# A change to a kernel

A Trainium2 kernel in Tile for eight cores. Each change is traced through the code before it is run; then its result is given, and at the end why.

## The inputs

From the reference program:

~~~python
D_MODEL = 2048
BATCH = 1
SEQ = 256
DEPTH = 1
CHUNK = 64
Q_BLOCK = 128
ATTN_WIDTH = D_MODEL // 2
ATTN_HEAD_DIM = 128
ATTN_HEADS = ATTN_WIDTH // ATTN_HEAD_DIM
CONV_CH = D_MODEL // 4
DW_CONV_LEN = 31
LRU_WIDTH = D_MODEL // 4
LRU_BLOCKS = 4
LRU_BLOCK_DIM = LRU_WIDTH // LRU_BLOCKS
LRU_CONV_LEN = 4
LRU_C = 8.0
MIX_WIDTH = ATTN_WIDTH + CONV_CH + LRU_WIDTH
IN_COLS = 3 * ATTN_WIDTH + 2 * CONV_CH + 2 * LRU_WIDTH
SPLITS = [ATTN_WIDTH, 2 * ATTN_WIDTH, 3 * ATTN_WIDTH,
          3 * ATTN_WIDTH + CONV_CH, 3 * ATTN_WIDTH + 2 * CONV_CH,
          3 * ATTN_WIDTH + 2 * CONV_CH + LRU_WIDTH]
D_FF = -(-8 * D_MODEL // (3 * 256)) * 256
EPS = 1e-6
kernel_name = "hybrid_stickbreak_conformer_rglru_block"
_first_inputs = setup_float32
_narrow_inputs = setup_float32
~~~

The reference program's inputs, by name, type and shape, before any split over the cores:

~~~text
x: bfloat16 [1, 256, 2048]
w_in: bfloat16 [1, 2048, 5120]
w_out: bfloat16 [1, 2048, 2048]
g_pre_mix: bfloat16 [1, 2048]
g_post_mix: bfloat16 [1, 2048]
g_pre_ffn: bfloat16 [1, 2048]
g_post_ffn: bfloat16 [1, 2048]
g_attn_grp: bfloat16 [1, 1024]
g_conv_grp: bfloat16 [1, 512]
g_lru_grp: bfloat16 [1, 512]
dw_conv_w: bfloat16 [1, 31, 512]
dw_conv_b: bfloat16 [1, 512]
conv_ln_g: bfloat16 [1, 512]
conv_ln_b: bfloat16 [1, 512]
lru_conv_w: bfloat16 [1, 4, 512]
lru_conv_b: bfloat16 [1, 512]
lru_w_a: bfloat16 [1, 4, 128, 128]
lru_b_a: bfloat16 [1, 512]
lru_w_i: bfloat16 [1, 4, 128, 128]
lru_b_i: bfloat16 [1, 512]
lru_lambda: bfloat16 [1, 512]
w_gate: bfloat16 [1, 2048, 5632]
w_up: bfloat16 [1, 2048, 5632]
w_down: bfloat16 [1, 5632, 2048]
~~~

## The kernel

This version passes the check below.

~~~python
import contextlib
import numpy as np
import ml_dtypes
import concourse.bass as bass
from concourse import mybir
BF = mybir.dt.bfloat16
F32 = mybir.dt.float32
AF = mybir.ActivationFunctionType
OP = mybir.AluOpType
ET = mybir.EngineType
AX = mybir.AxisListType
CORES = ("core_a", "core_b", "hbm")
ALL = [list(range(8))]
EPS = 1e-6
def input_shard_spec():
    return {
        "w_gate": (None, None, CORES),
        "w_up": (None, None, CORES),
        "w_down": (None, CORES, None),
        "w_out": (None, None, CORES),
    }
def _consts():
    p = np.arange(128)
    negtri = -(p[:, None] >= p[None, :]).astype(np.float32)
    negmask = np.where(p[:, None] >= p[None, :], -1e30, 0.0)
    early = np.concatenate([negtri, negmask, 0 * negmask, negmask], axis=1)
    big = np.zeros((128, 136))
    big[p, (p % 16) * 8 + 7] = 1.0
    esel = np.zeros((128, 128))
    for cb in range(8):
        esel[cb, :] = (p % 8 == cb)
    late = np.concatenate([esel, big], axis=1)
    return early.astype(ml_dtypes.bfloat16), late.astype(ml_dtypes.bfloat16)
def _consts32():
    p = np.arange(128)
    grp = (p[:, None] // 8 == p[None, :] // 8).astype(np.float32)
    selc = np.zeros((8, 128), np.float32)
    selc[0:4, :] = 1.0 / 512
    return grp, selc
def kernel(tc, ins, outs):
    nc = tc.nc
    V, S, G, PE = nc.vector, nc.scalar, nc.gpsimd, nc.tensor
    x = ins["x"]
    out = outs[0]
    iddram = nc.inline_tensor(np.eye(128).astype(ml_dtypes.bfloat16), name="kc_id")
    c_early, c_late = _consts()
    c_grp, c_selc = _consts32()
    edram = nc.inline_tensor(c_early, name="kc_early")
    ldram = nc.inline_tensor(c_late, name="kc_late")
    gdram = nc.inline_tensor(c_grp, name="kc_grp")
    sdram = nc.inline_tensor(c_selc, name="kc_selc")
    rdram = nc.inline_tensor(np.repeat((np.arange(8) >= 4).astype(np.float32)[:, None], 128, 1), name="kc_role")
    def after(d, *earlier):
        for e in earlier:
            tc.add_manual_dep(d.ins, e.ins.name,
                              mybir.DependencyInfo(mybir.DependencyClass.Sync, mybir.DependencyReason.DATA), reason="dma order")
        return d
    with tc.sbuf_pool(name="per", bufs=1) as per, tc.psum_pool(name="misc", bufs=1) as misc, \
            tc.manual_schedule(engines={ET.PE, ET.Activation, ET.DVE, ET.SP}):
        def T(shape, dt, name):
            return per.tile(shape, dt, name=name)
        def MM(shape, dt, name):
            return misc.tile(shape, dt, name=name, tag="mm", bufs=2)
        def small(name, w=1, dt=F32):
            return T([128, w], dt, name)
        early = contextlib.ExitStack()
        e1 = early.enter_context(tc.sbuf_pool(name="e1", bufs=1))
        def E1(shape, dt, name):
            return e1.tile(shape, dt, name=name)
        S.preload_act_table_set("natural_log_exp_and_others")
        zt = T([128, 512], BF, "zt")
        V.memset(zt[:], 0.0)
        ones32_t = T([128, 128], F32, "ones32")
        V.memset(ones32_t[:], 1.0)
        ones32 = ones32_t[:]
        negones32_t = E1([128, 128], F32, "negones32")
        V.memset(negones32_t[:], -1.0)
        ones_t = T([128, 128], BF, "ones")
        V.memset(ones_t[:], 1.0)
        ones = ones_t[:]
        xa = [E1([128, 2048], BF, f"xa{h}") for h in range(2)]
        xd = []
        ident_t = T([128, 128], BF, "ident")
        ident = ident_t[:]
        prm = T([16, 128], BF, "prm")
        prt = T([36, 128], BF, "prt")
        prb = T([27, 128], BF, "prb")
        for h in range(2):
            for c in range(2):
                xd.append(nc.sync.dma_start(out=xa[h][:, c * 1024:(c + 1) * 1024], in_=x[0, h * 128:(h + 1) * 128, c * 1024:(c + 1) * 1024]))
        nc.scalar.dma_start(out=ident, in_=iddram[:, :])
        nc.scalar.dma_start(out=prm[:], in_=ins["g_pre_mix"][0].rearrange("(k p) -> k p", p=128))
        pid = nc.partition_id()
        blk = pid & 3
        flag = T([128, 1], F32, "flag")
        nc.scalar.dma_start(out=flag[:], in_=rdram[bass.ds(pid, 1), :].rearrange("a (p b) -> (a p) b", b=1))
        nc.scalar.dma_start(out=prt[0:31, :], in_=ins["dw_conv_w"][0, :, bass.ds(blk * 128, 128)])
        nc.scalar.dma_start(out=prt[31:35, :], in_=ins["lru_conv_w"][0, :, bass.ds(blk * 128, 128)])
        nc.scalar.dma_start(out=prt[35:36, :], in_=ins["lru_lambda"][:, bass.ds(blk * 128, 128)])
        col512 = ["g_conv_grp", "g_lru_grp", "dw_conv_b", "lru_conv_b", "conv_ln_g", "conv_ln_b", "lru_b_a", "lru_b_i"]
        for i, n in ((2, "dw_conv_b"), (3, "lru_conv_b"), (6, "lru_b_a"), (7, "lru_b_i")):
            G.dma_start(out=prb[1 + i:2 + i, :], in_=ins[n][:, bass.ds(blk * 128, 128)])
        G.dma_start(out=prb[11:27, :], in_=ins["g_pre_ffn"][0].rearrange("(k p) -> k p", p=128))
        for i, n in ((4, "conv_ln_g"), (5, "conv_ln_b"), (0, "g_conv_grp"), (1, "g_lru_grp")):
            G.dma_start(out=prb[1 + i:2 + i, :], in_=ins[n][:, bass.ds(blk * 128, 128)])
        G.dma_start(out=prb[0:1, :], in_=ins["g_attn_grp"][:, bass.ds(pid * 128, 128)])
        G.dma_start(out=prb[9:11, :], in_=ins["g_pre_ffn"][0, bass.ds(pid * 256, 256)].rearrange("(k p) -> k p", p=128))
        wai = T([128, 2, 128], BF, "wai")
        cbe = E1([128, 512], BF, "cbe")
        cbl = T([128, 264], BF, "cbl")
        grp_t = T([128, 128], F32, "grp")
        selc = T([8, 128], F32, "selc")
        grp = grp_t[:]
        negtri, mask3 = cbe[:, 0:128], cbe[:, 128:512]
        esel, big = cbl[:, 0:128], cbl[:, 128:264]
        win = E1([128, 16, 640], BF, "win")
        wi = ins["w_in"]
        ca = 3072 + (pid & 4) * 256 + blk * 128
        cols = [ca, ca + 512, pid * 128, 1024 + pid * 128, 2048 + pid * 128]
        wind = []
        for i, c0 in enumerate(cols):
            d = nc.sync.dma_start(out=win[:, :, i * 128:(i + 1) * 128],
                                  in_=wi[0, :, bass.ds(c0, 128)].rearrange("(k p) c -> p k c", p=128))
            if i == 1:
                after(d, xd[3])
            elif i > 1:
                after(d, wind[i - 2])
            if i == 3:
                nc.sync.dma_start(out=wai[:, 0, :], in_=ins["lru_w_a"][0, bass.ds(blk, 1)].rearrange("n i o -> (n i) o"))
                nc.sync.dma_start(out=wai[:, 1, :], in_=ins["lru_w_i"][0, bass.ds(blk, 1)].rearrange("n i o -> (n i) o"))
                nc.sync.dma_start(out=cbe[:], in_=edram[:, :])
                nc.sync.dma_start(out=selc[:], in_=sdram[:, :])
            wind.append(d)
        epst = small("epst")
        V.memset(epst[:], EPS)
        def rs(dst, src, n):
            S.activation(dst, src, AF.Ln, scale=1.0 / n, bias=epst[:])
            S.activation(dst, dst, AF.Exp, scale=-0.5)
        lnrow = T([1, 512], F32, "lnrow")
        lnall = T([8, 512], F32, "lnall")
        payf = [T([128, 130], F32, f"pay{h}") for h in range(2)]
        pay = [t[:].bitcast(BF) for t in payf]
        rcvf = [T([128, 8, 130], F32, f"rcv{h}") for h in range(2)]
        rcv = [t[:].bitcast(BF) for t in rcvf]
        pay2f = [T([128, 131], F32, f"pay2{h}") for h in range(2)]
        pay2 = [t[:].bitcast(BF) for t in pay2f]
        rcv2f = [T([128, 8, 131], F32, f"rcv2{h}") for h in range(2)]
        rcv2 = [t[:].bitcast(BF) for t in rcv2f]
        pay3f = [T([128, 129], F32, f"pay3{h}") for h in range(2)]
        pay3 = [t[:].bitcast(BF) for t in pay3f]
        own3f = [T([128, 129], F32, f"own3{h}") for h in range(2)]
        own3 = [t[:].bitcast(BF) for t in own3f]
        PW = ((1024, 1024), (1024, 512, 512))
        rd = [[T([128, w], BF, f"rd{h}{w}{i}") for i, w in enumerate(ws)] for h, ws in enumerate(PW)]
        fall = [T([128, 8, 256], BF, f"fall{h}") for h in range(2)]
        def xchg(stream, items):
            with tc.collective(replica_groups=ALL, shared_outs=[o for o, _, _ in items], sems=len(items), stream=stream) as cc:
                todo = []
                for sem, (o, i, kw) in zip(cc.sems, items):
                    inc = cc.remote_dma_broadcast_einops(o, i, remote_sem=sem, **kw)
                    todo.append((sem, inc, o))
                for sem, inc, o in todo:
                    cc.wait_inc(sem, inc, acquire=[o])
        uT = E1([128, 16, 256], BF, "uT")
        xgT = T([128, 16, 256], BF, "xgT")
        ss = small("ss", 2)
        rx = small("rx", 2)
        prmT = T([128, 16], F32, "prmT")
        prtT = T([128, 36], F32, "prtT")
        prbT = T([128, 27], F32, "prbT")
        wo = T([128, 16, 256], BF, "wo")
        xcol = [E1([128, 256], BF, f"xcol{h}") for h in range(2)]
        xown = [T([128, 256], BF, f"xown{h}") for h in range(2)]
        gpm = T([128, 256], BF, "gpm")
        gpf8 = T([8, 256], BF, "gpf8")
        wgu = T([128, 16, 1408], BF, "wgu")
        wd = T([128, 6, 2048], BF, "wd")
        wq = []
        def wload(d, *gate):
            after(d, *([wq[-3]] if len(wq) >= 3 else []), *gate)
            wq.append(d)
        def wgu_piece(i, *gate):
            q, g = divmod(i, 2)
            wload(nc.sync.dma_start(out=wgu[:, 2 * q:2 * q + 2, g * 704:(g + 1) * 704],
                                    in_=ins[("w_gate", "w_up")[g]][0, q * 256:(q + 1) * 256].rearrange("(k p) c -> p k c", p=128)), *gate)
        with early, tc.psum_pool(name="ps1", bufs=1) as ps1:
            flb = ps1.tile([128, 512], F32, name="flb", tag="flb", bufs=1)
            def fill(n):
                for _ in range(n):
                    PE.matmul(flb[:], lhsT=zt[:, 0:128], rhs=zt[:], start=True, stop=True)
            fill(5)
            def ptr_(dst, src, n):
                pp = MM([128, n], BF, "pp")
                PE.transpose(pp[:], src[:], ident[0:n, 0:n])
                V.tensor_copy(dst[:], pp[:])
            def xtr(h, o):
                tp = ps1.tile([128, 8, 128], BF, name="tp", tag="tr", bufs=2)
                for k in range(8):
                    PE.transpose(tp[:, k, :], xa[h][:, (o * 8 + k) * 128:(o * 8 + k + 1) * 128], ident)
                return tp
            def xev(dst, tp, h, o, gT, g0, act):
                if act:
                    for k in range(8):
                        S.activation(dst[:, o * 8 + k, h * 128:(h + 1) * 128], tp[:, k, :], AF.Copy, scale=gT[:, g0 + o * 8 + k:g0 + o * 8 + k + 1])
                else:
                    V.tensor_tensor(dst[:, o * 8:o * 8 + 8, h * 128:(h + 1) * 128], tp[:],
                                    gT[:, g0 + o * 8:g0 + o * 8 + 8].unsqueeze(2).to_broadcast([128, 8, 128]), OP.mult)
            sqj = fall[1][:].rearrange("p a b -> p (a b)")
            tps = xtr(0, 0)
            ptr_(prmT, prm, 16)
            xev(uT, tps, 0, 0, prmT, 0, False)
            S.activation(sqj, xa[0][:], AF.Square, accum_out=ss[:, 0:1])
            xev(uT, xtr(0, 1), 0, 1, prmT, 0, False)
            xev(uT, xtr(1, 0), 1, 0, prmT, 0, False)
            xev(uT, xtr(1, 1), 1, 1, prmT, 0, False)
            S.activation(sqj, xa[1][:], AF.Square, accum_out=ss[:, 1:2])
            rs(rx[:], ss[:], 2048)
            ptr_(prtT, prt, 36)
            la1, la2, cl = small("la1"), small("la2"), small("cl")
            S.activation(la1[:], prtT[:, 35:36], AF.Abs)
            S.activation(la1[:], la1[:], AF.Exp, scale=-1.0)
            S.activation(la1[:], la1[:], AF.Ln, bias=1.0)
            S.preload_act_table_set("exp_and_others")
            flm = small("flm")
            V.tensor_scalar(flm[:], flag[:], 2.0, -1.0, OP.mult, OP.add)
            nfl = small("nfl")
            V.tensor_scalar(nfl[:], flag[:], -1.0, 1.0, OP.mult, OP.add)
            taps = small("taps", 31)
            dgx = E1([128, 2, 128], F32, "dgx")
            for h in range(2):
                V.tensor_scalar(dgx[:, h, :], ident, rx[:, h:h + 1], None, OP.mult)
            V.tensor_scalar(taps[:], prtT[:, 0:31], nfl[:], None, OP.mult)
            V.scalar_tensor_tensor(taps[:, 27:31], prtT[:, 31:35], flag[:], taps[:, 27:31], OP.mult, OP.add)
            diag = E1([128, 31, 128], BF, "diag")
            def mkdiag(a, b, eng=V):
                for k in range(a, b):
                    eng.tensor_scalar(diag[:, k, :], ident, taps[:, k:k + 1], None, OP.mult)
            mkdiag(24, 31, G)
            mkdiag(0, 8)
            def proj(i, ks=range(16), p=None):
                if p is None:
                    p = ps1.tile([128, 256], F32, name="pj", tag="pj", bufs=2)
                for k in ks:
                    PE.matmul(p[:], lhsT=win[:, k, i * 128:(i + 1) * 128], rhs=uT[:, k, :], start=(k == 0), stop=(k == 15))
                return p
            pa = proj(0)
            prb_ = MM([128, 256], F32, "prb_")
            PE.matmul(prb_[:], lhsT=ones32, rhs=dgx[:].rearrange("p h t -> p (h t)"), start=True, stop=True)
            rb = E1([128, 256], F32, "rb")
            S.activation(rb[:], prb_[:], AF.Copy)
            fill(2)
            aT = E1([128, 256], F32, "aT")
            V.tensor_tensor(aT[:], pa[:], rb[:], OP.mult)
            def col(i):
                return prbT[:, i:i + 1]
            upad = E1([128, 286], BF, "upad")
            V.memset(upad[:, 0:30], 0.0)
            mkdiag(8, 18)
            pb = proj(1)
            bT = E1([128, 256], F32, "bT")
            sg = E1([128, 256], F32, "sg")
            V.tensor_tensor(bT[:], pb[:], rb[:], OP.mult)
            S.activation(sg[:], bT[:], AF.Tanh, scale=0.5)
            tps = [xtr(0, o) for o in range(2)]
            mkdiag(18, 20)
            V.tensor_scalar(sg[:], sg[:], flm[:], 1.0, OP.max, OP.add)
            V.scalar_tensor_tensor(upad[:, 30:286], sg[:], 0.5, aT[:], OP.mult, OP.mult)
            mkdiag(20, 24)
            pc = ps1.tile([128, 256], F32, name="pc", tag="pj", bufs=2)
            def conv(a, b):
                for k in range(a, b):
                    PE.matmul(pc[:], lhsT=diag[:, k, :], rhs=upad[:, k:k + 256], start=(k == 0), stop=(k == 30))
            conv(0, 16)
            ptr_(prbT, prb, 27)
            conv(16, 31)
            def pick(a, b, name, w=1):
                t = small(name + "t", w)
                r = small(name, w)
                V.tensor_scalar(t[:], a, nfl[:], None, OP.mult)
                V.scalar_tensor_tensor(r[:], b, flag[:], t[:], OP.mult, OP.add)
                return r
            b2 = E1([128, 256], F32, "b2")
            S.activation(b2[:], bT[:], AF.Square)
            cbias = pick(col(3), col(4), "cbias")
            V.tensor_scalar(b2[:], b2[:], 0.044715, 1.0, OP.mult, OP.add)
            xev(xgT, tps[0], 0, 0, prbT, 11, False)
            V.tensor_tensor(b2[:], b2[:], bT[:], OP.mult)
            S.activation(b2[:], b2[:], AF.Tanh, scale=0.7978845608028654)
            V.tensor_scalar(la2[:], prtT[:, 35:36], -1.0, 0.0, OP.mult, OP.max)
            V.tensor_tensor(la2[:], la2[:], la1[:], OP.add)
            V.tensor_scalar(cl[:], la2[:], -4.0, None, OP.mult)
            nba = small("nba", 2)
            V.tensor_scalar(nba[:], prbT[:, 7:9], 0.5, None, OP.mult)
            pq = proj(2, range(0, 6))
            y12 = E1([128, 2, 256], BF, "y12")
            y1 = E1([128, 256], F32, "y1")
            V.tensor_scalar(y12[:, 0, :], pc[:], cbias[:], None, OP.add)
            S.activation(y12[:, 1, :], y12[:, 0, :], AF.Square)
            V.tensor_scalar(y1[:], pc[:], cbias[:], None, OP.add)
            pg = MM([128, 2, 256], F32, "pg")
            for g in range(2):
                PE.matmul(pg[:, g, :], lhsT=wai[:, g, :], rhs=y12[:, 0, :], start=True, stop=True)
            pln = MM([1, 512], F32, "pln")
            PE.matmul(pln[:], lhsT=ones[:, 0:1], rhs=y12[:].rearrange("p a t -> p (a t)"), start=True, stop=True)
            lnc = S.activation(lnrow[:], pln[:], AF.Copy)
            xchg("ln", [(lnall[:], lnrow[:], dict(repeat="R p f -> S (R p) f"))])
            for q in range(2):
                wload(nc.sync.dma_start(out=wo[:, 8 * q:8 * q + 8, :], in_=ins["w_out"][0, q * 1024:(q + 1) * 1024].rearrange("(k p) c -> p k c", p=128)), lnc)
            nc.sync.dma_start(out=gpm[:], in_=ins["g_post_mix"][:, bass.ds(pid * 256, 256)].to_broadcast([128, 256]))
            for h in range(2):
                nc.sync.dma_start(out=xcol[h][:], in_=x[0, h * 128:(h + 1) * 128, bass.ds(pid * 256, 256)])
            for i in range(2):
                wgu_piece(i)
            pq = proj(2, range(6, 16), pq)
            rr = E1([128, 2, 256], F32, "rr")
            for g in range(2):
                S.activation(rr[:, g, :], pg[:, g, :], AF.Tanh, scale=0.5, bias=nba[:, g:g + 1])
            la = E1([128, 256], F32, "la")
            V.tensor_scalar(la[:], rr[:, 0, :], cl[:], cl[:], OP.mult, OP.add)
            av = E1([128, 256], F32, "av")
            th = E1([128, 256], F32, "th")
            a2 = E1([128, 256], F32, "a2")
            S.activation(av[:], la[:], AF.Exp)
            S.activation(th[:], la[:], AF.Tanh)
            S.preload_act_table_set("natural_log_exp_and_others")
            S.activation(a2[:], av[:], AF.Square)
            V.scalar_tensor_tensor(b2[:], b2[:], 1.0, bT[:], OP.add, OP.mult)
            negtri32 = E1([128, 128], F32, "negtri32")
            V.tensor_copy(negtri32[:], negtri)
            nlb, m80b = small("nlb"), small("m80b")
            V.tensor_scalar(nlb[:], col(6), -1.0, None, OP.mult)
            V.tensor_scalar(m80b[:], col(6), -1.0, -42.0, OP.mult, OP.add)
            gaux = pick(col(1), col(2), "gaux")
            qT = E1([128, 256], BF, "qT")
            V.tensor_tensor(qT[:], pq[:], rb[:], OP.mult)
            V.scalar_tensor_tensor(a2[:], a2[:], 1.0, th[:], OP.add, OP.mult)
            V.tensor_scalar(a2[:], a2[:], -1.0, 1e-18, OP.mult, OP.max)
            pk = proj(3, range(0, 8))
            pbc = MM([128, 512], F32, "pbc")
            PE.matmul(pbc[:], lhsT=selc[:], rhs=lnall[:], start=True, stop=True)
            pk = proj(3, range(8, 16), pk)
            msq, ec = la, th
            var = E1([128, 256], F32, "var")
            yc = E1([128, 256], F32, "yc")
            S.activation(msq[:], pbc[:, 0:256], AF.Square)
            V.tensor_tensor(yc[:], y1[:], pbc[:, 0:256], OP.subtract)
            V.tensor_tensor(var[:], pbc[:, 256:512], msq[:], OP.subtract)
            V.tensor_scalar(var[:], var[:], 0.0, None, OP.max)
            S.activation(var[:], var[:], AF.Ln, bias=epst[:])
            S.activation(var[:], var[:], AF.Exp, scale=-0.5)
            S.activation(a2[:], a2[:], AF.Ln)
            S.activation(a2[:], a2[:], AF.Exp, scale=0.5)
            kT = E1([128, 256], BF, "kT")
            V.scalar_tensor_tensor(rr[:, 1, :], rr[:, 1, :], 1.0, y1[:], OP.add, OP.mult)
            V.scalar_tensor_tensor(kT[:], pk[:], 128.0 ** -0.5, rb[:], OP.mult, OP.mult)
            V.tensor_tensor(yc[:], yc[:], var[:], OP.mult)
            V.tensor_scalar(ec[:], yc[:], col(5), m80b[:], OP.mult, OP.max)
            S.activation(ec[:], ec[:], AF.Exp, scale=-1.0, bias=nlb[:])
            V.tensor_tensor(a2[:], a2[:], rr[:, 1, :], OP.mult)
            pv = ps1.tile([128, 256], F32, name="pv", tag="pj", bufs=2)
            vv = E1([128, 256], BF, "vv")
            def vproj(h, ks):
                for k in ks:
                    PE.matmul(pv[:, h * 128:(h + 1) * 128], lhsT=uT[:, k, h * 128:(h + 1) * 128], rhs=win[:, k, 512:640],
                              start=(k == 0), stop=(k == 15), skip_group_check=True)
            def vevict(h):
                V.tensor_scalar(vv[:, h * 128:(h + 1) * 128], pv[:, h * 128:(h + 1) * 128], rx[:, h:h + 1], None, OP.mult)
            z = ps1.tile([128, 512], F32, name="z", tag="z", bufs=1)
            ab = E1([128, 384], F32, "ab")
            sp = E1([128, 384], F32, "sp")
            wT = E1([128, 384], BF, "wT")
            PE.matmul(z[:, 0:384], lhsT=ident, rhs=mask3, start=True, stop=True)
            vproj(0, range(0, 6))
            PE.matmul(z[:, 0:256], lhsT=kT[:, 0:128], rhs=qT[:], start=False, stop=True, skip_group_check=True)
            PE.matmul(z[:, 256:384], lhsT=kT[:, 128:256], rhs=qT[:, 128:256], start=False, stop=True, skip_group_check=True)
            vproj(0, range(6, 16))
            zz = z[:, 0:384]
            S.activation(ab[:], zz, AF.Abs)
            S.activation(ab[:], ab[:], AF.Exp, scale=-1.0)
            S.activation(ab[:], ab[:], AF.Ln, bias=1.0)
            S.activation(ec[:], ec[:], AF.Ln, bias=1.0)
            S.activation(ec[:], ec[:], AF.Exp, scale=-1.0)
            hs = E1([128, 256], F32, "hs")
            V.tensor_tensor_scan(hs[:], av[:], a2[:], 0.0, OP.mult, OP.add)
            V.tensor_scalar(yc[:], yc[:], col(5), col(6), OP.mult, OP.add)
            V.scalar_tensor_tensor(sp[:], zz, 0.0, ab[:], OP.max, OP.add)
            vproj(1, range(0, 4))
            PE.matmul(z[:, 0:256], lhsT=negtri32[:], rhs=sp[:, 0:256], start=False, stop=True, skip_group_check=True)
            PE.matmul(z[:, 128:256], lhsT=negones32_t[:], rhs=sp[:, 256:384], start=False, stop=True, skip_group_check=True)
            PE.matmul(z[:, 256:384], lhsT=negtri32[:], rhs=sp[:, 256:384], start=False, stop=True, skip_group_check=True)
            vproj(1, range(4, 16))
            S.activation(wT[:], zz, AF.Exp)
            yl = E1([128, 256], F32, "yl")
            V.scalar_tensor_tensor(yl[:], hs[:], 0.25, b2[:], OP.mult, OP.mult)
            V.tensor_scalar(yl[:], yl[:], flag[:], None, OP.mult)
            vevict(0)
            V.tensor_tensor(yc[:], yc[:], ec[:], OP.mult)
            vevict(1)
            V.scalar_tensor_tensor(yc[:], yc[:], nfl[:], yl[:], OP.mult, OP.add)
            py = ps1.tile([128, 256], F32, name="py", tag="pj", bufs=2)
            PE.matmul(py[:], lhsT=vv[:, 0:128], rhs=wT[:, 0:256], start=True, stop=True)
            PE.matmul(py[:, 128:256], lhsT=vv[:, 128:256], rhs=wT[:, 256:384], start=False, stop=True, skip_group_check=True)
            sqa = E1([128, 256], BF, "sqa")
            sqx = E1([128, 256], BF, "sqx")
            S.activation(sqx[:], yc[:], AF.Square)
            S.activation(sqa[:], py[:], AF.Square)
            pst = MM([128, 4], F32, "pst")
            payd = []
            for h in range(2):
                V.tensor_scalar(pay[h][:, 128:256], yc[:, h * 128:(h + 1) * 128], gaux[:], None, OP.mult)
            for h in range(2):
                t = slice(h * 128, h * 128 + 128)
                V.tensor_scalar(pay[h][:, 0:128], py[:, t], col(0), None, OP.mult)
                PE.matmul(pst[:, 2 * h + 1:2 * h + 2], lhsT=sqx[:, t], rhs=ones[:, 0:1], start=True, stop=True)
                PE.matmul(pst[:, 2 * h:2 * h + 1], lhsT=sqa[:, t], rhs=ones[:, 0:1], start=True, stop=True)
            for h in range(2):
                payd.append(V.tensor_copy(pay[h][:, 256:260].bitcast(F32), pst[:, 2 * h:2 * h + 2]))
                xchg(f"e2{h}", [(rcvf[h][:], payf[h][:], dict(repeat="R p f -> S p R f"))])
            for i in range(2, 7):
                wgu_piece(i, payd[1])
            for d, i_ in ((xown[0][:], x[0, bass.ds(pid * 16, 16), :].rearrange("t (c f) -> (t c) f", f=256)),
                          (xown[1][:], x[0, bass.ds(pid * 16 + 128, 16), :].rearrange("t (c f) -> (t c) f", f=256)),
                          (gpf8[:], ins["g_post_ffn"][0].rearrange("(c f) -> c f", f=256)),
                          (cbl[:], ldram[:, :]), (grp, gdram[:, :])):
                nc.sync.dma_start(out=d, in_=i_)
            xev(xgT, tps[1], 0, 1, prbT, 11, False)
            tps = [xtr(1, o) for o in range(2)]
            xev(xgT, tps[0], 1, 0, prbT, 11, False)
            fill(6)
            pos, sts_, p2d = [], [], []
            def oproj(h):
                poa = ps1.tile([128, 256], F32, name="poa", tag="pj", bufs=2)
                pox = ps1.tile([128, 2, 256], F32, name="pox", tag="z" if h == 0 else "flb", bufs=1)
                pos.append((poa, pox))
                st = E1([128, 3], F32, f"st{h}")
                sview = rcv[h][:, :, 256:260].bitcast(F32)
                V.tensor_reduce(st[:, 0:1], sview[:, :, 0], AX.X, OP.add)
                V.tensor_reduce(st[:, 1:3], sview[:, :, 1].rearrange("p (g r) -> p g r", g=2), AX.X, OP.add)
                V.tensor_scalar(st[:, 0:1], st[:, 0:1], 0.5, None, OP.mult)
                rs(st[:], st[:], 512)
                sts_.append(st)
                for r in range(8):
                    PE.matmul(poa[:], lhsT=rcv[h][:, r, 0:128], rhs=wo[:, r, :], start=(r == 0), stop=(r == 7))
                for g in range(2):
                    for r in range(4):
                        PE.matmul(pox[:, g, :], lhsT=rcv[h][:, 4 * g + r, 128:256], rhs=wo[:, 8 + 4 * g + r, :], start=(r == 0), stop=(r == 3))
            def omix(h):
                poa, pox = pos[h]
                st = sts_[h]
                y = (aT, bT)[h]
                S.activation(y[:], poa[:], AF.Copy, scale=st[:, 0:1])
                V.scalar_tensor_tensor(y[:], pox[:, 0, :], st[:, 1:2], y[:], OP.mult, OP.add)
                V.scalar_tensor_tensor(y[:], pox[:, 1, :], st[:, 2:3], y[:], OP.mult, OP.add)
                V.tensor_tensor(pay3[h][:, 0:256], y[:], gpm[:], OP.mult)
            def osend(h):
                y = (aT, bT)[h]
                sts = E1([128, 3], F32, f"sts{h}")
                jy = E1([128, 256], BF, f"jy{h}")
                jz = E1([128, 256], BF, f"jz{h}")
                yg = pay3[h][:, 0:256]
                S.activation(jy[:], y[:], AF.Square, accum_out=sts[:, 0:1])
                S.activation(jy[:], yg, AF.Square, accum_out=sts[:, 2:3])
                tp2 = MM([128, 2, 128], BF, "tp2")
                for c in range(2):
                    PE.transpose(tp2[:, c, :], yg[:, c * 128:(c + 1) * 128], ident)
                V.scalar_tensor_tensor(jz[:], yg, 2.0, xcol[h][:], OP.mult, OP.mult, accum_out=sts[:, 1:2])
                for c in range(2):
                    V.tensor_scalar(pay2[h][:, c * 128:(c + 1) * 128], tp2[:, c, :], col(9 + c), None, OP.mult)
                p2d.append(V.tensor_copy(pay2[h][:, 256:262].bitcast(F32), sts[:]))
                V.tensor_copy(pay3[h][:, 256:258].bitcast(F32), sts[:, 0:1])
                xchg(f"e3{h}", [(rcv2f[h][:], pay2f[h][:], dict(repeat="R p f -> S p R f")),
                                (own3f[h][:], pay3f[h][:], dict(rearrange="R (S t) f -> S (t R) f"))])
            oproj(0)
            omix(0)
            oproj(1)
            osend(0)
            omix(1)
            osend(1)
            xev(xgT, tps[1], 1, 1, prbT, 11, False)
            for i in range(7, 16):
                wgu_piece(i, p2d[1])
            for n in range(4):
                wload(nc.sync.dma_start(out=wd[:, 0:5, n * 512:(n + 1) * 512],
                                        in_=ins["w_down"][0, 0:640, n * 512:(n + 1) * 512].rearrange("(k p) c -> p k c", p=128)))
            wload(nc.sync.dma_start(out=wd[0:64, 5, :], in_=ins["w_down"][0, 640:704, :]))
            gpf = T([128, 256], F32, "gpf")
        with tc.sbuf_pool(name="e2", bufs=1) as e2:
            def E2(shape, dt, name):
                return e2.tile(shape, dt, name=name)
            pd = [[E2([128, w], BF, f"pd{h}{w}{i}") for i, w in enumerate(ws)] for h, ws in enumerate(PW)]
            fin = [E2([128, 256], BF, f"fin{h}") for h in range(2)]
            r2 = [small(f"r2{h}") for h in range(2)]
            f = [E2([128, 704], BF, f"f{h}") for h in range(2)]
            v = [E2([128, 16, 128], BF, f"v{h}") for h in range(2)]
            hown = [E2([128, 256], F32, f"hown{h}") for h in range(2)]
            with tc.psum_pool(name="ps2", bufs=1, reuse_waits="tile") as ps2:
                def vprep(h):
                    st = E2([128, 3], F32, f"st2{h}")
                    V.tensor_reduce(st[:], rcv2[h][:, :, 256:262].bitcast(F32).rearrange("p r s -> p s r"), AX.X, OP.add)
                    r1 = small(f"r1{h}")
                    rs(r1[:], st[:, 0:1], 2048)
                    dg = E2([128, 128], BF, f"dg{h}")
                    V.tensor_scalar(dg[:], ident, r1[:], None, OP.mult)
                    pr = MM([128, 128], F32, "pr")
                    PE.matmul(pr[:], lhsT=ones, rhs=dg[:], start=True, stop=True)
                    r1b = E2([128, 128], BF, f"r1b{h}")
                    S.activation(r1b[:], pr[:], AF.Copy)
                    def vmul(q):
                        vs = v[h][:, 4 * q:4 * q + 4, :]
                        src = rcv2[h][:, 2 * q:2 * q + 2, 0:256].rearrange("p r (c t) -> p r c t", c=2)
                        V.tensor_tensor(vs.rearrange("p (r c) t -> p r c t", c=2), src,
                                        r1b[:].unsqueeze(1).unsqueeze(1).to_broadcast([128, 2, 2, 128]), OP.mult)
                    def vadd(q):
                        vs = v[h][:, 4 * q:4 * q + 4, :]
                        V.tensor_tensor(vs, vs, xgT[:, 4 * q:4 * q + 4, h * 128:(h + 1) * 128], OP.add)
                    vmul(0)
                    for q in range(4):
                        if q < 3:
                            vmul(q + 1)
                        vadd(q)
                    V.tensor_scalar(r2[h][:], st[:, 2:3], r1[:], st[:, 1:2], OP.mult, OP.add)
                    V.tensor_scalar(r2[h][:], r2[h][:], r1[:], ss[:, h:h + 1], OP.mult, OP.add)
                    rs(r2[h][:], r2[h][:], 2048)
                def ownres(h):
                    ps_own = MM([128, 1], F32, "ps_own")
                    so = small(f"so{h}")
                    V.tensor_copy(so[:], own3[h][:, 256:258].bitcast(F32))
                    PE.matmul(ps_own[:], lhsT=grp, rhs=so[:], start=True, stop=True)
                    ro = small(f"ro{h}")
                    rs(ro[:], ps_own[:], 2048)
                    V.scalar_tensor_tensor(hown[h][:], own3[h][:, 0:256], ro[:], xown[h][:], OP.mult, OP.add)
                BW = ((0, 256), (256, 512), (512, 704))
                def bank(i, name):
                    return ps2.tile([128, 512], F32, name=name, tag=f"b{i}", bufs=1)
                pf = [[bank(3 * h + j, f"pf{h}{j}") for j in range(3)] for h in range(2)]
                def up(h, k):
                    wk = wgu[:, k, :].rearrange("p (g c) -> p g c", g=2)
                    for j, (c0, c1) in enumerate(BW):
                        PE.matmul(pf[h][j][:, 0:2 * (c1 - c0)].rearrange("p (g c) -> p g c", g=2), lhsT=v[h][:, k, :], rhs=wk[:, :, c0:c1], start=(k == 0), stop=(k == 15))
                def act(h):
                    sl = E2([128, 704], F32, f"sl{h}")
                    for j, (c0, c1) in enumerate(BW):
                        w = c1 - c0
                        S.activation(sl[:, c0:c1], pf[h][j][:, 0:w], AF.Silu, scale=r2[h][:])
                        V.scalar_tensor_tensor(f[h][:, c0:c1], pf[h][j][:, w:2 * w], r2[h][:], sl[:, c0:c1], OP.mult, OP.mult)
                vprep(0)
                for k in range(4):
                    up(0, k)
                vprep(1)
                for k in range(4, 16):
                    up(0, k)
                    if k >= 6:
                        up(1, k - 6)
                    if k == 7:
                        pgf = MM([128, 256], F32, "pgf")
                        PE.matmul(pgf[:], lhsT=esel[0:8, :], rhs=gpf8[:], start=True, stop=True)
                        V.tensor_copy(gpf[:], pgf[:])
                        ownres(0)
                        ownres(1)
                        S.preload_act_table_set("silu_and_others")
                act(0)
                for k in range(10, 15):
                    up(1, k)
                fT = [E2([128, 6, 128], BF, f"fT{h}") for h in range(2)]
                def ftr(h):
                    ptf = MM([128, 6, 128], BF, "ptf")
                    for c in range(6):
                        w = 128 if c < 5 else 64
                        PE.transpose(ptf[0:w, c, :], f[h][:, c * 128:c * 128 + w], ident)
                    V.tensor_copy(fT[h][:, 0:3, :], ptf[:, 0:3, :])
                    S.activation(fT[h][:, 3:5, :], ptf[:, 3:5, :], AF.Copy)
                    S.activation(fT[h][0:64, 5, :], ptf[0:64, 5, :], AF.Copy)
                PCS = (((0, 2), (2, 4)), ((0, 2), (2, 3), (3, 4)))
                def down(h, n):
                    pdn = bank(n, "pdn")
                    for c in range(6):
                        w = 128 if c < 5 else 64
                        PE.matmul(pdn[:], lhsT=fT[h][0:w, c, :], rhs=wd[0:w, c, n * 512:(n + 1) * 512], start=(c == 0), stop=(c == 5))
                    for i, (n0, n1) in enumerate(PCS[h]):
                        if n0 <= n < n1:
                            o = pd[h][i][:, (n - n0) * 512:(n - n0 + 1) * 512]
                            if n % 2:
                                S.activation(o, pdn[:], AF.Copy)
                            else:
                                V.tensor_copy(o, pdn[:])
                            if n == n1 - 1:
                                xchg(f"d{h}{i}", [(rd[h][i][:], pd[h][i][:], dict(rearrange="R (S t) f -> S (R t) f"))])
                pz = [bank(4 + h, f"pz{h}") for h in range(2)]
                def gsum(h, i):
                    n0, n1 = PCS[h][i]
                    for c in range(2 * n0, 2 * n1):
                        PE.matmul(pz[h][:, 0:256], lhsT=big[:, 7 - c:135 - c], rhs=rd[h][i][:, (c - 2 * n0) * 256:(c - 2 * n0 + 1) * 256], start=(c == 0), stop=(c == 7))
                def fin_(h):
                    jo = E2([128, 256], BF, f"jo{h}")
                    so = small(f"sz{h}")
                    S.activation(jo[:], pz[h][:, 0:256], AF.Square, accum_out=so[:])
                    o1 = E2([128, 256], F32, f"o1{h}")
                    V.tensor_tensor(o1[:], pz[h][:, 0:256], gpf[:], OP.mult)
                    pso = MM([128, 1], F32, "pso")
                    PE.matmul(pso[:], lhsT=grp, rhs=so[:], start=True, stop=True)
                    ro = small(f"rz{h}")
                    rs(ro[:], pso[:], 2048)
                    V.scalar_tensor_tensor(fin[h][:], o1[:], ro[:], hown[h][:], OP.mult, OP.add)
                    xchg(f"f{h}", [(fall[h][:], fin[h][:], dict(repeat="R p f -> S p R f"))])
                    nc.sync.dma_start(
                        out=out[0, h * 128:(h + 1) * 128, :].rearrange("(r t) (c f) -> (t c) r f", r=8, c=8),
                        in_=fall[h][:])
                ftr(0)
                up(1, 15)
                down(0, 0)
                down(0, 1)
                act(1)
                S.preload_act_table_set("natural_log_exp_and_others")
                down(0, 2)
                ftr(1)
                down(0, 3)
                down(1, 0)
                down(1, 1)
                gsum(0, 0)
                gsum(0, 1)
                down(1, 2)
                fin_(0)
                down(1, 3)
                for i in range(3):
                    gsum(1, i)
                fin_(1)
~~~

## The check

Each version is built for the chip and then run in the instruction-level simulator with its race detector on. The run must end, and the outputs must be finite and agree with the reference within bounds. A version can fail by a data race, a semaphore race, a deadlock, NaN or inf, wrong values, a read of memory that it has not written, or a refusal by the build. The simulator fills memory that was never written with NaN and refuses most reads of bytes that still belong to an earlier tile. Tile gives a tile its slot at its first write; tiles of one tag take their slots in the order in which the code first writes them, while other ready work may be reordered; a deadlock over slots is found when the kernel is built.

## Change 1, to the kernel above

~~~diff
--- before.py
+++ after.py
@@ -151,7 +151,8 @@
         own3f = [T([128, 129], F32, f"own3{h}") for h in range(2)]
         own3 = [t[:].bitcast(BF) for t in own3f]
         PW = ((1024, 1024), (1024, 512, 512))
-        rd = [[T([128, w], BF, f"rd{h}{w}{i}") for i, w in enumerate(ws)] for h, ws in enumerate(PW)]
+        srow = [T([1, 128], F32, f"srow{h}") for h in range(2)]
+        srall = [T([8, 128], F32, f"srall{h}") for h in range(2)]
         fall = [T([128, 8, 256], BF, f"fall{h}") for h in range(2)]
         def xchg(stream, items):
             with tc.collective(replica_groups=ALL, shared_outs=[o for o, _, _ in items], sems=len(items), stream=stream) as cc:
@@ -208,11 +209,12 @@
             sqj = fall[1][:].rearrange("p a b -> p (a b)")
             tps = xtr(0, 0)
             ptr_(prmT, prm, 16)
+            fill(2)
             xev(uT, tps, 0, 0, prmT, 0, False)
             S.activation(sqj, xa[0][:], AF.Square, accum_out=ss[:, 0:1])
-            xev(uT, xtr(0, 1), 0, 1, prmT, 0, False)
-            xev(uT, xtr(1, 0), 1, 0, prmT, 0, False)
-            xev(uT, xtr(1, 1), 1, 1, prmT, 0, False)
+            for h, o in ((0, 1), (1, 0), (1, 1)):
+                xev(uT, xtr(h, o), h, o, prmT, 0, False)
+                fill(3)
             S.activation(sqj, xa[1][:], AF.Square, accum_out=ss[:, 1:2])
             rs(rx[:], ss[:], 2048)
             ptr_(prtT, prt, 36)
@@ -235,7 +237,9 @@
             def mkdiag(a, b, eng=V):
                 for k in range(a, b):
                     eng.tensor_scalar(diag[:, k, :], ident, taps[:, k:k + 1], None, OP.mult)
+            ident32 = E1([128, 128], F32, "ident32")
             mkdiag(24, 31, G)
+            G.tensor_copy(ident32[:], ident)
             mkdiag(0, 8)
             def proj(i, ks=range(16), p=None):
                 if p is None:
@@ -244,11 +248,11 @@
                     PE.matmul(p[:], lhsT=win[:, k, i * 128:(i + 1) * 128], rhs=uT[:, k, :], start=(k == 0), stop=(k == 15))
                 return p
             pa = proj(0)
+            fill(2)
             prb_ = MM([128, 256], F32, "prb_")
             PE.matmul(prb_[:], lhsT=ones32, rhs=dgx[:].rearrange("p h t -> p (h t)"), start=True, stop=True)
             rb = E1([128, 256], F32, "rb")
             S.activation(rb[:], prb_[:], AF.Copy)
-            fill(2)
             aT = E1([128, 256], F32, "aT")
             V.tensor_tensor(aT[:], pa[:], rb[:], OP.mult)
             def col(i):
@@ -302,7 +306,7 @@
                 PE.matmul(pg[:, g, :], lhsT=wai[:, g, :], rhs=y12[:, 0, :], start=True, stop=True)
             pln = MM([1, 512], F32, "pln")
             PE.matmul(pln[:], lhsT=ones[:, 0:1], rhs=y12[:].rearrange("p a t -> p (a t)"), start=True, stop=True)
-            lnc = S.activation(lnrow[:], pln[:], AF.Copy)
+            lnc = V.tensor_copy(lnrow[:], pln[:])
             xchg("ln", [(lnall[:], lnrow[:], dict(repeat="R p f -> S (R p) f"))])
             for q in range(2):
                 wload(nc.sync.dma_start(out=wo[:, 8 * q:8 * q + 8, :], in_=ins["w_out"][0, q * 1024:(q + 1) * 1024].rearrange("(k p) c -> p k c", p=128)), lnc)
@@ -323,16 +327,18 @@
             S.activation(av[:], la[:], AF.Exp)
             S.activation(th[:], la[:], AF.Tanh)
             S.preload_act_table_set("natural_log_exp_and_others")
-            S.activation(a2[:], av[:], AF.Square)
             V.scalar_tensor_tensor(b2[:], b2[:], 1.0, bT[:], OP.add, OP.mult)
             negtri32 = E1([128, 128], F32, "negtri32")
             V.tensor_copy(negtri32[:], negtri)
+            xev(xgT, tps[1], 0, 1, prbT, 11, False)
             nlb, m80b = small("nlb"), small("m80b")
             V.tensor_scalar(nlb[:], col(6), -1.0, None, OP.mult)
             V.tensor_scalar(m80b[:], col(6), -1.0, -42.0, OP.mult, OP.add)
             gaux = pick(col(1), col(2), "gaux")
             qT = E1([128, 256], BF, "qT")
             V.tensor_tensor(qT[:], pq[:], rb[:], OP.mult)
+            V.tensor_tensor(a2[:], av[:], av[:], OP.mult)
+            V.scalar_tensor_tensor(rr[:, 1, :], rr[:, 1, :], 1.0, y1[:], OP.add, OP.mult)
             V.scalar_tensor_tensor(a2[:], a2[:], 1.0, th[:], OP.add, OP.mult)
             V.tensor_scalar(a2[:], a2[:], -1.0, 1e-18, OP.mult, OP.max)
             pk = proj(3, range(0, 8))
@@ -351,7 +357,6 @@
             S.activation(a2[:], a2[:], AF.Ln)
             S.activation(a2[:], a2[:], AF.Exp, scale=0.5)
             kT = E1([128, 256], BF, "kT")
-            V.scalar_tensor_tensor(rr[:, 1, :], rr[:, 1, :], 1.0, y1[:], OP.add, OP.mult)
             V.scalar_tensor_tensor(kT[:], pk[:], 128.0 ** -0.5, rb[:], OP.mult, OP.mult)
             V.tensor_tensor(yc[:], yc[:], var[:], OP.mult)
             V.tensor_scalar(ec[:], yc[:], col(5), m80b[:], OP.mult, OP.max)
@@ -375,20 +380,21 @@
             PE.matmul(z[:, 256:384], lhsT=kT[:, 128:256], rhs=qT[:, 128:256], start=False, stop=True, skip_group_check=True)
             vproj(0, range(6, 16))
             zz = z[:, 0:384]
-            S.activation(ab[:], zz, AF.Abs)
-            S.activation(ab[:], ab[:], AF.Exp, scale=-1.0)
+            V.tensor_scalar(ab[:], zz, 40.0, None, OP.min)
+            S.activation(ab[:], ab[:], AF.Exp)
             S.activation(ab[:], ab[:], AF.Ln, bias=1.0)
             S.activation(ec[:], ec[:], AF.Ln, bias=1.0)
             S.activation(ec[:], ec[:], AF.Exp, scale=-1.0)
             hs = E1([128, 256], F32, "hs")
             V.tensor_tensor_scan(hs[:], av[:], a2[:], 0.0, OP.mult, OP.add)
             V.tensor_scalar(yc[:], yc[:], col(5), col(6), OP.mult, OP.add)
-            V.scalar_tensor_tensor(sp[:], zz, 0.0, ab[:], OP.max, OP.add)
-            vproj(1, range(0, 4))
+            V.tensor_tensor(sp[:], zz, ab[:], OP.max)
+            vproj(1, range(0, 16))
+            fill(3)
             PE.matmul(z[:, 0:256], lhsT=negtri32[:], rhs=sp[:, 0:256], start=False, stop=True, skip_group_check=True)
             PE.matmul(z[:, 128:256], lhsT=negones32_t[:], rhs=sp[:, 256:384], start=False, stop=True, skip_group_check=True)
             PE.matmul(z[:, 256:384], lhsT=negtri32[:], rhs=sp[:, 256:384], start=False, stop=True, skip_group_check=True)
-            vproj(1, range(4, 16))
+            fill(2)
             S.activation(wT[:], zz, AF.Exp)
             yl = E1([128, 256], F32, "yl")
             V.scalar_tensor_tensor(yl[:], hs[:], 0.25, b2[:], OP.mult, OP.mult)
@@ -423,15 +429,21 @@
                           (gpf8[:], ins["g_post_ffn"][0].rearrange("(c f) -> c f", f=256)),
                           (cbl[:], ldram[:, :]), (grp, gdram[:, :])):
                 nc.sync.dma_start(out=d, in_=i_)
-            xev(xgT, tps[1], 0, 1, prbT, 11, False)
             tps = [xtr(1, o) for o in range(2)]
-            xev(xgT, tps[0], 1, 0, prbT, 11, False)
+            for o in range(2):
+                xev(xgT, tps[o], 1, o, prbT, 11, False)
             fill(6)
             pos, sts_, p2d = [], [], []
             def oproj(h):
                 poa = ps1.tile([128, 256], F32, name="poa", tag="pj", bufs=2)
                 pox = ps1.tile([128, 2, 256], F32, name="pox", tag="z" if h == 0 else "flb", bufs=1)
                 pos.append((poa, pox))
+                for r in range(8):
+                    PE.matmul(poa[:], lhsT=rcv[h][:, r, 0:128], rhs=wo[:, r, :], start=(r == 0), stop=(r == 7))
+                for g in range(2):
+                    for r in range(4):
+                        PE.matmul(pox[:, g, :], lhsT=rcv[h][:, 4 * g + r, 128:256], rhs=wo[:, 8 + 4 * g + r, :], start=(r == 0), stop=(r == 3))
+            def ostat(h):
                 st = E1([128, 3], F32, f"st{h}")
                 sview = rcv[h][:, :, 256:260].bitcast(F32)
                 V.tensor_reduce(st[:, 0:1], sview[:, :, 0], AX.X, OP.add)
@@ -439,11 +451,6 @@
                 V.tensor_scalar(st[:, 0:1], st[:, 0:1], 0.5, None, OP.mult)
                 rs(st[:], st[:], 512)
                 sts_.append(st)
-                for r in range(8):
-                    PE.matmul(poa[:], lhsT=rcv[h][:, r, 0:128], rhs=wo[:, r, :], start=(r == 0), stop=(r == 7))
-                for g in range(2):
-                    for r in range(4):
-                        PE.matmul(pox[:, g, :], lhsT=rcv[h][:, 4 * g + r, 128:256], rhs=wo[:, 8 + 4 * g + r, :], start=(r == 0), stop=(r == 3))
             def omix(h):
                 poa, pox = pos[h]
                 st = sts_[h]
@@ -463,20 +470,27 @@
                 tp2 = MM([128, 2, 128], BF, "tp2")
                 for c in range(2):
                     PE.transpose(tp2[:, c, :], yg[:, c * 128:(c + 1) * 128], ident)
+                prow = MM([1, 128], F32, "prow")
+                PE.matmul(prow[:], lhsT=sts[:, 0:1], rhs=ident32[:], start=True, stop=True)
                 V.scalar_tensor_tensor(jz[:], yg, 2.0, xcol[h][:], OP.mult, OP.mult, accum_out=sts[:, 1:2])
+                V.tensor_copy(srow[h][:], prow[:])
                 for c in range(2):
                     V.tensor_scalar(pay2[h][:, c * 128:(c + 1) * 128], tp2[:, c, :], col(9 + c), None, OP.mult)
                 p2d.append(V.tensor_copy(pay2[h][:, 256:262].bitcast(F32), sts[:]))
                 V.tensor_copy(pay3[h][:, 256:258].bitcast(F32), sts[:, 0:1])
-                xchg(f"e3{h}", [(rcv2f[h][:], pay2f[h][:], dict(repeat="R p f -> S p R f")),
+                xchg(f"e3{h}", [(srall[h][:], srow[h][:], dict(repeat="R p f -> S (R p) f")),
+                                (rcv2f[h][:], pay2f[h][:], dict(repeat="R p f -> S p R f")),
                                 (own3f[h][:], pay3f[h][:], dict(rearrange="R (S t) f -> S (t R) f"))])
+            ostat(0)
             oproj(0)
             omix(0)
             oproj(1)
             osend(0)
+            ostat(1)
             omix(1)
             osend(1)
-            xev(xgT, tps[1], 1, 1, prbT, 11, False)
+            flb = ps1.tile([128, 512], F32, name="flb2", tag="tr", bufs=2)
+            fill(4)
             for i in range(7, 16):
                 wgu_piece(i, p2d[1])
             for n in range(4):
@@ -488,6 +502,7 @@
             def E2(shape, dt, name):
                 return e2.tile(shape, dt, name=name)
             pd = [[E2([128, w], BF, f"pd{h}{w}{i}") for i, w in enumerate(ws)] for h, ws in enumerate(PW)]
+            rd = [[E2([128, w], BF, f"rd{h}{w}{i}") for i, w in enumerate(ws)] for h, ws in enumerate(PW)]
             fin = [E2([128, 256], BF, f"fin{h}") for h in range(2)]
             r2 = [small(f"r2{h}") for h in range(2)]
             f = [E2([128, 704], BF, f"f{h}") for h in range(2)]
@@ -495,36 +510,38 @@
             hown = [E2([128, 256], F32, f"hown{h}") for h in range(2)]
             with tc.psum_pool(name="ps2", bufs=1, reuse_waits="tile") as ps2:
                 def vprep(h):
+                    pr = MM([128, 128], F32, "pr")
+                    PE.matmul(pr[:], lhsT=ones32[0:8, :], rhs=srall[h][:], start=True, stop=True)
+                    lnr = E2([128, 128], F32, f"lnr{h}")
+                    r1b = E2([128, 128], BF, f"r1b{h}")
+                    S.activation(lnr[:], pr[:], AF.Ln, scale=1.0 / 2048, bias=epst[:])
+                    S.activation(r1b[:], lnr[:], AF.Exp, scale=-0.5)
                     st = E2([128, 3], F32, f"st2{h}")
                     V.tensor_reduce(st[:], rcv2[h][:, :, 256:262].bitcast(F32).rearrange("p r s -> p s r"), AX.X, OP.add)
                     r1 = small(f"r1{h}")
                     rs(r1[:], st[:, 0:1], 2048)
-                    dg = E2([128, 128], BF, f"dg{h}")
-                    V.tensor_scalar(dg[:], ident, r1[:], None, OP.mult)
-                    pr = MM([128, 128], F32, "pr")
-                    PE.matmul(pr[:], lhsT=ones, rhs=dg[:], start=True, stop=True)
-                    r1b = E2([128, 128], BF, f"r1b{h}")
-                    S.activation(r1b[:], pr[:], AF.Copy)
-                    def vmul(q):
-                        vs = v[h][:, 4 * q:4 * q + 4, :]
-                        src = rcv2[h][:, 2 * q:2 * q + 2, 0:256].rearrange("p r (c t) -> p r c t", c=2)
-                        V.tensor_tensor(vs.rearrange("p (r c) t -> p r c t", c=2), src,
-                                        r1b[:].unsqueeze(1).unsqueeze(1).to_broadcast([128, 2, 2, 128]), OP.mult)
-                    def vadd(q):
-                        vs = v[h][:, 4 * q:4 * q + 4, :]
-                        V.tensor_tensor(vs, vs, xgT[:, 4 * q:4 * q + 4, h * 128:(h + 1) * 128], OP.add)
-                    vmul(0)
-                    for q in range(4):
-                        if q < 3:
-                            vmul(q + 1)
-                        vadd(q)
+                    def vmul(a, n):
+                        src = rcv2[h][:, a // 2:(a + n) // 2, 0:256].rearrange("p r (c t) -> p r c t", c=2)
+                        V.tensor_tensor(v[h][:, a:a + n, :].rearrange("p (r c) t -> p r c t", c=2), src,
+                                        r1b[:].unsqueeze(1).unsqueeze(1).to_broadcast([128, n // 2, 2, 128]), OP.mult)
+                    def vadd(a, n):
+                        vs = v[h][:, a:a + n, :]
+                        V.tensor_tensor(vs, vs, xgT[:, a:a + n, h * 128:(h + 1) * 128], OP.add)
+                    cks = ((0, 2), (2, 2), (4, 4), (8, 4), (12, 4))
+                    vmul(*cks[0])
+                    for i in range(5):
+                        if i < 4:
+                            vmul(*cks[i + 1])
+                        vadd(*cks[i])
                     V.tensor_scalar(r2[h][:], st[:, 2:3], r1[:], st[:, 1:2], OP.mult, OP.add)
                     V.tensor_scalar(r2[h][:], r2[h][:], r1[:], ss[:, h:h + 1], OP.mult, OP.add)
                     rs(r2[h][:], r2[h][:], 2048)
-                def ownres(h):
-                    ps_own = MM([128, 1], F32, "ps_own")
+                def ownsum(h):
                     so = small(f"so{h}")
                     V.tensor_copy(so[:], own3[h][:, 256:258].bitcast(F32))
+                    return so
+                def ownres(h, so):
+                    ps_own = MM([128, 1], F32, "ps_own")
                     PE.matmul(ps_own[:], lhsT=grp, rhs=so[:], start=True, stop=True)
                     ro = small(f"ro{h}")
                     rs(ro[:], ps_own[:], 2048)
@@ -551,12 +568,14 @@
                     up(0, k)
                     if k >= 6:
                         up(1, k - 6)
-                    if k == 7:
+                    if k == 10:
                         pgf = MM([128, 256], F32, "pgf")
                         PE.matmul(pgf[:], lhsT=esel[0:8, :], rhs=gpf8[:], start=True, stop=True)
                         V.tensor_copy(gpf[:], pgf[:])
-                        ownres(0)
-                        ownres(1)
+                        sos = [ownsum(h) for h in range(2)]
+                    if k == 12:
+                        for h in range(2):
+                            ownres(h, sos[h])
                         S.preload_act_table_set("silu_and_others")
                 act(0)
                 for k in range(10, 15):
@@ -615,11 +634,11 @@
                 ftr(1)
                 down(0, 3)
                 down(1, 0)
-                down(1, 1)
                 gsum(0, 0)
                 gsum(0, 1)
+                down(1, 1)
+                fin_(0)
                 down(1, 2)
-                fin_(0)
                 down(1, 3)
                 for i in range(3):
                     gsum(1, i)
~~~

### Trace

1. Hunks in order. (a) `rd` leaves `per`; `srow` [1,128] and `srall` [8,128] F32 join it. (b) Fills go in around the `uT` transposes. (c) `ident32` in `e1`, copied on Pool. (d) `fill(2)` moves ahead of `prb_`. (e) `lnrow` is copied by Vector. (f) `a2 = av*av` on Vector; the `tps[1]` eviction and the `rr[:,1]` update move earlier. (g) Softplus becomes `max(z, ln(1+exp(min(z,40))))`. (h) `vproj(1)` runs whole, with fills. (i) Both `xev(...,1,o)` run together. (j) `ostat` is split from `oproj`. (k) `prow` on tag `mm`, and a third item in the `e3` exchange. (l) `flb2` on tag `tr`. (m) `rd` goes to `e2`. (n) `vprep` builds `r1b` from `srall`. (o) `ownsum`/`ownres` at k=10/12. (p) `gsum(0,*)` and `fin_(0)` move earlier.

2. SBUF space. `rd` is (1024+1024+1024+512+512)*2 = 8192 B per partition. `per` changes by -8192 + 4*512 = -6144, and `e1` by +512. The `per`+`e1` phase, which is the large one (about 205 KB with `win`, `xa`, `diag`), shrinks by 5632 B. The `per`+`e2` phase changes by -6144 + 8192 + 1024 (`lnr`) - 512 (`dg`) = +2560. There `per` is about 130 KB and `e2` about 44 KB, far under 208 KiB. Space closes.

3. Do the fills disturb anything? `fill` writes `flb[:]` with `start=True`, so it clears has_written bits in its own bank only. The closure reads the current `flb`: the first tile up to `fill(6)`, and `flb2` for the final `fill(4)`. `pox` for h=1 takes tag `flb` after `fill(6)`, so the old tile's last write precedes it. The banks of `z` and `pv` are separate.

4. Tag `tr`, two slots. First writes run: four `uT` tiles, `xtr(0,0)`, `xtr(0,1)`, `xtr(1,0)`, `xtr(1,1)`, `flb2`. The reader of `xtr(0,1)` is now the moved `xev(xgT, tps[1], 0, 1, ...)`, where `tps` is still `[xtr(0,o) ...]`; `prbT` was written before the second conv part. `xtr(1,*)` needs both earlier evictions, which Vector issues well before. `flb2` needs the eviction of `xtr(1,0)`, issued before `ostat(0)`. Its size is 512*4 = 2048 B, the same as 8*128*2. No cycle; all four quarters of `xgT` are still written.

5. `lnrow` on Vector. Vector writes `y12[:,0]` and `y1`, then waits for `pln`. PE needs `y12[:,1]` from ScalarE, which needs only `y12[:,0]`. `pg` and `pln` take the two `mm` slots, whose last users (`prb_`, then `pp` of `prbT`) are already read. `lnc` remains an instruction with `.ins`, usable as a gate.

6. `a2` and `rr`. `av` and `th` come from ScalarE before the `natural_log_exp` preload. `a2 = av*av` precedes `(a2+1)*th`, as the old Square did. `rr[:,1]` is written by Tanh earlier, and `y1` exists; its only later reader is `a2*rr[:,1]`. The values are the same.

7. Softplus. At z = -1e30: min gives -1e30, Exp gives 0, Ln(1) = 0, max is 0, as before. At z = 0: ln 2, and max(0, 0.693) is right. At z = 50: exp(40) = 2.35e17 is finite in F32, Ln gives 40, max is 50. Between, softplus(z) exceeds z, so max picks it; an Exp error of 165 ULP becomes about 1e-5 absolute. Does the Ln input leave a sane range? The existing `m80b` path already lets exp reach e^42, which is larger. Both Vector instructions take one PSUM operand (`zz`); `ab` is SBUF, which meets the one-PSUM-input limit that the Trainium skill's PSUM page sets.

8. `vproj(1, range(0,16))` starts with `start=True` in the bank holding finished half 0. That clears bits, not data, and half 0 has had all 16 k's, so nothing more accumulates there. The order of the `z` matmuls is unchanged, so their bits stay set.

9. `ostat`/`oproj`. `sts_` gets index 0 before `omix(0)`, index 1 before `omix(1)`; `pos` is filled by `oproj`. PE runs `oproj(0)`, `oproj(1)`, then `osend(0)`'s transposes, as before. `ostat(1)` needs only `rcv[1]`, which does not depend on any core's `e30` exchange.

10. `prow`. `lhsT=sts[:,0:1]` is F32 [128,1], `rhs=ident32` F32 [128,128], out [1,128] F32, K=128: a legal fp32 matmul that transposes the column. `ident32` is written on Pool from SBUF `ident`, long before. Order on `mm`: `tp2`, `prow`, `tp2`, `prow`, `pr`, `pr`. Each earlier holder is read by Vector (`srow` copy, `pay2`) without needing the later tile. `prow` waits for ScalarE's first accum only.

11. Exchange `e3`: three items, `sems=len(items)` = 3. `srall` uses the same form as `lnall`: `R p f -> S (R p) f`, 8 rows of 128. `srow` is written by `V.tensor_copy(srow[h][:], prow[:])` before `xchg`. `wait_inc(..., acquire=[o])` covers `srall`.

12. `rd` in `e2` overlays `e1` bytes. Could a fast peer write into a slow core's `rd` while that core still uses `win` or `uT`? `rd[h][i]` is in `shared_outs` of its collective, through which peers are held until the destination is ready, and the slot is taken at the first write, after the `e1` releases. `fall[1]` already relies on such a hand-over, having served as `sqj` scratch. How the ready signal takes a pool-overlay release is not in the printed lines; the declaration through `shared_outs` is what closes it.

13. `vprep`. `ones32[0:8,:]` against `srall` gives, on every partition p and token t, the sum over cores of y². Ln with 1/2048 and eps, then Exp(-0.5), equals the old broadcast `r1`. Chunks: (0,2) reads ranks 0:1, (2,2) ranks 1:2, (4,4) 2:4, (12,4) 6:8; the ks 0 to 15 are covered once. The loop i=0 issues vmul(2,2) then vadd(0,2); i=4 only vadd(12,4). `r1` is still computed for `r2`.

14. `ownsum` writes `so` at k=10; `ownres` reads it at k=12, its Ln/Exp before the Silu preload. `hown` is read much later.

15. Tail. PE: down(1,0), gsum(0,0), gsum(0,1), down(1,1), pso, down(1,2). gsum(0,1) waits for peers' down(0,3), which every core issues before its own gsum. `pz[0]` on b4 follows `pf[1][1]`, read in `act(1)`. Tag b1 order stays pf, pdn(0,1), pdn(1,1). Exchange `f0` now precedes `d11` on all cores alike, and the output DMA on SP waits only for `f0`. No cross-core cycle appears.

16. Weighing: no fault was found in values, slots, space or order. The riskiest new access is the remote write into `rd` over former `e1` bytes, closed by `shared_outs=[o ...]` with the `acquire` wait. The forecast is that the version passes.

Verdict before the run: it passes the check (chance of passing: 80 in 100).

### Result

The version passed the check.

## Why change 1 passed

A near version deadlocked:

~~~text
concourse.bass_interp.DeadlockException: Deadlock detected!
Tile pox_704 (needed by I-713, InstMatmult from kernel.py::445) is waiting for a slot of tag 'flb' of pool 'ps1' (bufs=1); all of that tag's slots are held by flb_205.
If the tiles on a line above must be live at the same time, raise bufs= for their tag or give some of them another tag.
Core 0, ins I-714, InstMatmult from kernel.py::445 deadlocked waiting for instruction I-713, InstMatmult from kernel.py::445 to start in instruction I-714
Core 0, ins I-715, InstMatmult from kernel.py::445 deadlocked waiting for instruction I-714, InstMatmult from kernel.py::445 to start in instruction I-715
[cut]
~~~

From that version to this one:

~~~diff
--- before.py
+++ after.py
@@ -490,4 +490,5 @@
             omix(1)
             osend(1)
+            flb = ps1.tile([128, 512], F32, name="flb2", tag="tr", bufs=2)
             fill(4)
             for i in range(7, 16):
~~~

The place most likely to break is the last `fill(4)` after `osend(1)`. `pox` for h=1 takes tag `flb`, which has `bufs=1`, and the first `flb` tile holds that slot until its last accessor has run. `flb = ps1.tile([128, 512], F32, name="flb2", tag="tr", bufs=2)` rebinds the name that `fill` reads. The old tile therefore ends at `fill(6)`, ahead of `oproj(1)` in code order.

Without that line, `fill(4)` writes the old tile after `pox` is needed. PE is among the engines of `tc.manual_schedule`, so its order stands: `pox` waits for a slot that only a later matmul on the same engine can free. The message says this: `pox_704` waits for tag `flb`, "all of that tag's slots are held by flb_205". The rule comes from the message and from the stated slot allocation.

The new tile is the ninth on `tr`, after four for `uT`, two `xtr(0,o)` and two `xtr(1,o)`. Its slot frees once `xev(xgT, tps[o], 1, o, prbT, 11, False)` has read the h=1 transposes, which Vector issues before `ostat(0)`; no cycle forms. In the kernel before the change nothing fills after `fill(6)`.

The trace in hindsight. The forecast was right. Step 3 decided it: "The closure reads the current `flb`", with the old tile's last write at `fill(6)`; step 4 closed the other half, tag `tr`. The near version's run confirms the first half, and the passing run is consistent with both.

Step 7 gives only a rough figure where it says "an Exp error of 165 ULP becomes about 1e-5 absolute": that is about the error at z = 0, and the bound, 165 × 2^-23, is about 2.0e-5. Its conclusion holds.

Step 12 rested on lines that are not printed, namely how the ready signal takes the release of `e1` bytes under `rd`. The passing run shows no race there in the simulator; no chip run is shown. The pass also agrees, on the inputs of the check, with what steps 7 and 13 say of the values and step 15 of the cross-core order.

To carry over. When a late write to a long-lived PSUM tile is added under a manual engine order, check whether another tile of the same single-slot tag is first written before it on the same engine; if so, give the late write a tile on a tag whose earlier holders are already read, or, as the message says, raise `bufs=` for the tag or give one of the two tiles another tag.
